# A change to a kernel

A Trainium2 kernel in raw Bass. Each change is traced through the code before it is run; then its result is given, and at the end why.

## The inputs

From the reference program:

~~~python
D_MODEL = 1024
BATCH = 1
SEQ = 256
DEPTH = 2
N_MIXERS = 2
N_META = 16
D_FF = 2816
CONV_WIDTH = 3
HEAD_DIM = 64
V_DIM = 2 * HEAD_DIM
N_HEADS = D_MODEL // (2 * HEAD_DIM)
ROT_DIM = HEAD_DIM // 4
ROPE_THETA = 500000.0
Q_BLOCK = 128
FRONT_PAD = Q_BLOCK - N_META
N_CONV_LAYERS = (DEPTH + N_MIXERS - 1) // N_MIXERS
N_ATTN_LAYERS = DEPTH // N_MIXERS
NORM_EPS = 1e-6
SUBLN_EPS = 1e-5
NEG_INF = -1e30
HGRN_HEADS = 4
HGRN_KEY = 128
HGRN_VAL = 128
HGRN_KW = HGRN_HEADS * HGRN_KEY
HGRN_VW = HGRN_HEADS * HGRN_VAL
HGRN_CHUNK = 64
POOL_WINDOWS = (2, 4, 8, 16)
POOL_GROUP = 128
POOL_WIDTH = POOL_GROUP * len(POOL_WINDOWS)
FOX_HEADS = 16
FOX_HEAD_DIM = 64
FOX_WIDTH = FOX_HEADS * FOX_HEAD_DIM
FOX_BLOCK = 128
EVEN_IN = 2 * HGRN_KW + 2 * HGRN_VW + 2 * POOL_WIDTH
EVEN_MIX = HGRN_VW + POOL_WIDTH
ODD_IN = 4 * FOX_WIDTH + FOX_HEADS
N_EVEN = (DEPTH + 1) // 2
N_ODD = DEPTH // 2
EPS = 1e-6
_drawn_inputs = setup_inputs
def setup_inputs(seed=0):
    out = dict(first_inputs(seed))
    for name, value in second_inputs(seed + 1).items():
        if name != "x":
            out[name + "_2"] = value
    return out
def setup_inputs(seed=0):
    import zlib
    import numpy as np
    out = dict(_drawn_inputs(seed))
    spreads = {}
    factors = {'attn_subln_g': 4.893,
     'ln_ffn2': 3.231,
     'norm_g_2': 5.641,
     'ada_b_2': 5.787,
     'hgrn_lb_2': 8.0,
     'hgrn_onorm_g_2': 8.0,
     'pool_scale_2': 8.0,
     'fox_b_f_2': 4.202,
     'fox_qnorm_g_2': 8.0,
     'fox_knorm_g_2': 8.0}
    for name, (base, spread) in spreads.items():
        noise = np.random.default_rng([zlib.crc32(name.encode()), seed]).standard_normal(out[name].shape)
        drawn = base * np.exp(spread * noise) if base else spread * noise
        out[name] = __import__('jax').numpy.asarray(drawn.astype(out[name].dtype))
    for name, factor in factors.items():
        out[name] = (out[name] * factor).astype(out[name].dtype)
    return out
~~~

## The kernel

This version passes the check below. Parts that the changes do not touch are left out, as marked.

~~~python
import numpy as np
import concourse.bass as bass
from concourse import mybir
from contextlib import ExitStack
F32 = mybir.dt.float32
F32R = mybir.dt.float32r
I32 = mybir.dt.int32
BF16 = mybir.dt.bfloat16
ALU = mybir.AluOpType
ACT = mybir.ActivationFunctionType
AX = mybir.AxisListType
P = 128
D = 1024
DC = D // P
META = 16
SEQ = 256
T = META + SEQ
FF = 2816
FC = FF // P
HALF = FC // 2
W8, W11 = DC * P, HALF * P
SLOTS = 4
HEADS = 8
# ... lines 24 to 30 left out
FIRST_QUAD = {}
_q = 0
for _name, _n in STAGES:
    FIRST_QUAD[_name] = _q
# ... lines 35 to 39 left out
    at = 0
# ... lines 41 to 48 left out
    return slice(META, T) if phase in REAL else slice(0, T)
def width(phase):
    return SEQ if phase in REAL else T
# ... lines 52 to 69 left out
        self.sem, self.total, self.phases, self.now = sem, 0, {}, {}
    def phase(self, name, steps, times=1):
        self.phases[name] = (self.total, steps, times)
        self.total += len(steps) * times
    def at(self, phase, step, i=0):
        base, steps, _ = self.phases[phase]
        return base + len(steps) * i + steps.index(step) + 1
    def step(self, phase, step):
        _, steps, _ = self.phases[phase]
        k = self.now.get(phase, 0)
        assert steps[k % len(steps)] == step, (phase, step, steps[k % len(steps)])
        self.now[phase] = k + 1
        return self.sem
def build(nc, w8, w11, ada_w, params_in, consts_in, masks_in, pool_w, bands_in, fl_w, x_in, out):
    ctx = ExitStack()
    with ctx:
# ... lines 86 to 89 left out
        raw = sb("raw", [P, SLOTS, W11])
        w_hi = sb("w_hi", [P, SLOTS, W11], F32R)
        w_lo = sb("w_lo", [P, SLOTS, W11], F32R)
# ... lines 93 to 96 left out
        a_hi = sb("a_hi", [P, FC, T], F32R)
        a_lo = sb("a_lo", [P, FC, T], F32R)
# ... lines 99 to 110 left out
        def part(at, n=T):
# ... lines 112 to 115 left out
        probs = part(0, 2 * (T + P + META)).rearrange("p (c k) -> p c k", c=2)
        at1, at2, atm, head_out = part(4, SEQ), arena[:, 4 * T + SEQ:4 * T + SEQ + P], part(6, SEQ), part(7, SEQ)
        ident_b, causal_b = (arena[:, 22 * T + i * 64:22 * T + i * 64 + 64].bitcast(BF16) for i in range(2))
        KA = P + META
# ... lines 120 to 148 left out
        band0 = flat_work[:, 0:4 * (P + META)].rearrange("p (g t) -> p g t", g=4)
        band1 = flat_work[:, 4 * (P + META):4 * T].rearrange("p (g t) -> p g t", g=4)
# ... lines 151 to 170 left out
        bank = [ctx.enter_context(nc.psum_tensor(f"bank{i}", [P, 512], F32)) for i in range(8)]
        STAT, ADA = bank[4], bank[5]
        raw_in = [sem(f"raw_in{s}") for s in range(SLOTS)]
        w_hi_ready, w_lo_ready, unit_done = sem("w_hi_ready"), sem("w_lo_ready"), sem("unit_done")
# ... lines 175 to 178 left out
        act, vec, pe, pool = (Steps(sem(n)) for n in ("scalar_steps", "vector_steps", "tensor_steps", "gpsimd_steps"))
# ... lines 180 to 202 left out
        ENTER_ACT = (["hi0", "sq0", "hi1", "sq1"] + [f"{a}{c + e}" for c in (2, 4, 6) for a in ("hi", "sq") for e in (0, 1)])
        ENTER_VEC = ["t0", "h0", "t1", "lo0", "h1", "t2", "lo1", "h2", "t4", "lo2", "lo3", "h4", "t6", "lo4", "lo5", "h6",
# ... lines 205 to 219 left out
        def declare_ffn(k):
            g, d = f"gu{k}", f"dn{k}"
            if k == 0:
                act.phase("pre0", [f"hi{c}" for c in range(DC)] + [f"sq{c}" for c in range(DC)])
                vec.phase("pre0", [f"lo{c}" for c in range(DC)])
            act.phase(g + "q", ["am"])
            declare_stat(f"pre{k}")
            act.phase(g + "r", ["silu0", "silu1", "hi0", "hi1"])
            vec.phase(g + "q", ["a0", "a1", "ar", "tg0", "ur0", "tg1", "ur1", "full0", "lo0", "full1", "lo1"])
            act.phase(g, ["am", "silu0", "hi0", "silu1", "hi1"], 10)
            vec.phase(g, ["tg0", "a0", "a1", "ar", "ur0", "full0", "lo0", "tg1", "ur1", "full1", "lo1"], 10)
            act.phase(d + "a", ["am"])
            act.phase(d, ["sq0", "f0", "sq1", "f1"], 4)
# ... lines 233 to 238 left out
        def declare_out1(n, res):
            act.phase(n, ["sq0", "f0", "sq1", "f1", "sq2", "f2", "sq3", "f3"], 2)
# ... lines 241 to 251 left out
        vec.phase("cin0", [a for u in range(4) for a in [f"e{u}"] + (["u0", "w20", "w10", "w00", "full0", "lo0"] if u == 2 else [])])
        for u in range(4, 4 * QUADS["cin"]):
            c = u // 3
            vec.phase(f"cin{u}", [f"e{u}"] + ([f"u{c}", f"w2{c}", f"w1{c}", f"w0{c}", f"full{c}", f"lo{c}"] if u % 3 == 2 else []))
        act.phase("conv", [f"hi{c}" for c in CH])
# ... lines 257 to 265 left out
        pool.phase("prea", ["tr0", "tr1", "tr2"])
        UNITS = SLOTS * QUADS["ain"]
        PERIODS = range(HEADS + 3)
        def head(h):
# ... lines 270 to 279 stand in the diff
                vec.phase(f"v{p}", ["v"])
            if head(p - 1):
                vec.phase(f"max{p - 1}", ["mA0", "mB0", "mA1", "mB1", "n"])
            if head(p - 2):
                vec.phase(f"full{p - 2}", ["full"])
        for p in PERIODS:
            if head(p) and p:
                act.phase(f"q{p}", ["q"])
            if p == 1:
# ... lines 289 to 294 stand in the diff
                act.phase(f"at{p - 2}", ["atm", "at1", "at2"])
                act.phase(f"osq{p - 2}", ["osq"])
            if head(p - 1):
                act.phase(f"vn{p - 1}", ["vn", "vm"])
            if head(p - 2):
                act.phase(f"on{p - 2}", ["ln", "r"])
            if head(p - 1):
                act.phase(f"e{p - 1}", ["eA0", "eB0", "eA1", "eB1"])
        pe.phase("swap0", ["pq", "pk"])
        pe.phase("prea", ["ss"])
        for p in PERIODS:
            if head(p - 1) and p > 1:
                pe.phase(f"swap{p - 1}", ["pq", "pk"])
            if head(p - 2):
                pe.phase(f"tr{p - 2}", ["tr"])
                pe.phase(f"o{p - 2}", ["o"])
            if head(p - 1):
# ... lines 312 to 317 stand in the diff
        vec.phase("mod3", ["mod"])
        vec.phase("res3", ["t0", "h0", "t1", "h1", "t2", "h2", "t4", "h4", "t6", "h6"])
        def declare_pre(n):
            act.phase(n, names([("sq", c) for c in range(DC)]) + ["ln", "r"] + names([("hi", c) for c in range(DC)]))
            pe.phase(n, names([("ss", c) for c in range(DC)]))
            vec.phase(n, ["gs"] + names(lagged("t", "lo")))
# ... lines 324 to 327 left out
        act.phase("hg2", ["sq1", "hi0", "hi1"])
# ... lines 329 to 334 left out
        for a in (0, 2):
            HG_VEC += [f"on{a}", f"full{a}", f"on{a + 1}", f"full{a + 1}", f"lo{a}", f"lo{a + 1}"]
# ... lines 337 to 356 left out
        for p in FOX_PERIODS:
# ... lines 358 to 364 left out
            if pair(p - 3):
                act.phase(f"fhi{p - 3}", ["hi"])
# ... lines 367 to 377 left out
        for p in FOX_PERIODS:
# ... lines 379 to 381 left out
            if pair(p - 3):
                vec.phase(f"flo{p - 3}", ["lo"])
# ... lines 384 to 403 left out
        vec.phase("oout", ["h0", "h1", "h2", "h3"], 2)
# ... lines 405 to 408 left out
            name, first = GAIN[phase]
            return half_g[:, first, c:c + 1] if name == "half" else par(name, first + c)
        IN_PRE = {"gu0": "pre0", "cin": "prec", "gu1": "pre1", "gu2": "pre2", "ain": "prea", "gu3": "pre3",
                  "ein": "pree", "oin": "preo"}
# ... lines 413 to 419 stand in the diff
            body(0, True, False)
            with eng.Fori(1, n - 1) as j:
                body(j, False, False)
            body(n - 1, False, True)
        block = ctx.enter_context(nc.Block())
        @block.sync
        def _(sp):
# ... lines 427 to 434 left out
            def load(stage, i):
                src, n = (w11, W11) if wide(stage) else (w8, W8)
                q = FIRST_QUAD[stage] + i
                for s in range(SLOTS):
                    if not (isinstance(i, int) and q == 0):
                        sp.wait_ge(w_lo_ready, SLOTS * q - SLOTS + s + 1)
                    sp.dma_start(raw[:, s, 0:n],
                                 src[bass.ds(unit_base(stage) + SLOTS * i + s, 1), :, :].rearrange("a p n -> (a p) n")
                                 ).then_inc(raw_in[s], 16)
# ... lines 444 to 467 left out
            sp.wait_ge(vec.sem, vec.at("oout", "h3", 0))
            sp.dma_start(out[:, 0:4, :], h[:, 0:4, META:T]).then_inc(out_done, 16)
            for s in range(SLOTS):
                sp.wait_ge(vec.sem, vec.at("oout", f"h{s}", 1))
                sp.dma_start(out[:, 4 + s, :], h[:, 4 + s, META:T]).then_inc(out_done, 16)
# ... lines 473 to 485 stand in the diff
                    if nxt:
                        split_hi(nxt, 0, s)
                else:
                    split_hi(stage, i + 1, s)
# ... lines 490 to 504 left out
            def upper(phase, c):
                ts, n = toks(phase), width(phase)
                sc.activation(x_hi[:, c, 0:n], h[:, c, ts], ACT.Copy, scale=gain(phase, c)).then_inc(act.step(phase, f"hi{c}"), 1)
# ... lines 508 to 510 left out
            def enter(phase, stage):
                for step in ENTER_ACT:
                    c = int(step[2:])
                    if step[:2] == "hi":
# ... lines 515 to 518 left out
                    if step == "sq3":
                        split_hi(stage, 0, 3)
                for s in range(SLOTS):
                    if stage == "ain" and s == 3:
                        sc.wait_ge(unit_done, SLOTS * FIRST_QUAD["ain"] + 2)
                        sc.activation(q_raw[0], bank[4][:, 0:T], ACT.Copy).then_inc(act.step("first", "q"), 1)
                        sc.activation(k_raw[0], bank[6][:, 0:T], ACT.Copy).then_inc(act.step("first", "k"), 1)
                    split_hi(stage, 1, s)
# ... lines 527 to 529 left out
            def pre(phase, ready):
# ... lines 531 to 536 left out
                for c in range(DC):
                    sc.wait_ge(vec.sem, vec.at(phase, f"t{c}"))
                    sc.activation(x_hi[:, c, 0:n], xt[:, c % 2, 0:n], ACT.Identity, bias=mod[:, l, 0, c:c + 1]
                                  ).then_inc(act.step(phase, f"hi{c}"), 1)
            def ada(phase, i):
                sc.wait_ge(ada_in, 16 * i + 16)
                for c in range(DC):
                    last = sc.activation(ada_raw[:, c, :], ada_raw[:, c, :], ACT.Copy, scale=cond[:, c:c + 1])
                last.then_inc(act.step(phase, "am"), 1)
            def ffn(k):
# ... lines 547 to 554 left out
                def upper_a(phase, p, i):
                    sc.wait_ge(vec.sem, gu_step(vec, g, f"full{p}", i))
                    sc.activation(a_hi[:, bass.ds(2 * i + p, 1), 0:n].rearrange("p a t -> p (a t)"), u_t[:, p, 0:n], ACT.Copy
                                  ).then_inc(act.step(phase, f"hi{p}"), 1)
# ... lines 559 to 562 left out
                def gu_quad(i):
                    ada(g, 12 * k + i)
                    for p in range(2):
                        split_next(g, i, 2 * p)
                        silu(g, p, i)
                        split_next(g, i, 2 * p + 1)
# ... lines 569 to 576 left out
                def dn_quad(i):
                    q = FIRST_QUAD[d] + i
                    for p in range(2):
                        o = 2 * i + p
                        split_next(d, i, 2 * p)
# ... lines 582 to 585 left out
                        sc.activation(f[:, bass.ds(o, 1), 0:n].rearrange("p a t -> p (a t)"), bank[2 * p][:, 0:n],
                                      ACT.Copy, scale=half_g[:, first, bass.ds(o, 1)]).then_inc(act.step(d, f"f{p}"), 1)
                        if not (isinstance(i, int) and i == 3 and p == 1):
                            split_next(d, i, 2 * p + 1)
                quads(d, dn_quad)
                res_norm(f"res{k}")
            def evacuate(stage, n, t0=0):
                def quad(i):
                    q = FIRST_QUAD[stage] + i
                    for s in range(SLOTS):
                        sc.wait_ge(unit_done, SLOTS * q + s + 1)
                        sc.activation(arena[:, bass.ds((SLOTS * i + s) * n, n)], bank[s][:, t0:t0 + n], ACT.Copy
                                      ).then_inc(act.step(stage, f"e{s}"), 1)
                        split_next(stage, i, s)
                quads(stage, quad)
            def out1(stage, res):
                n = width(stage)
                for i in range(2):
                    q = FIRST_QUAD[stage] + i
                    for s in range(SLOTS):
                        o = SLOTS * i + s
                        sc.wait_ge(unit_done, SLOTS * q + s + 1)
                        if o >= 2:
# ... lines 609 to 615 stand in the diff
                def quad(i):
                    for s in range(SLOTS):
                        split_next(stage, i, s)
                quad(1)
# ... lines 620 to 634 left out
            for s in range(SLOTS):
                split_hi("gu0", 0, s)
                square("pre0", 2 * s)
                square("pre0", 2 * s + 1)
            for s in range(SLOTS):
                split_hi("gu0", 1, s)
# ... lines 641 to 643 left out
            def conv_upper(c):
                sc.wait_ge(vec.sem, vec.at("cin0" if c == 0 else f"cin{3 * c + 2}", f"full{c}"))
                sc.activation(a_hi[:, c, :], arena[:, (3 * c + 1) * T:(3 * c + 2) * T], ACT.Copy).then_inc(act.step("conv", f"hi{c}"), 1)
            conv_upper(0)
            for u in range(4, SLOTS * QUADS["cin"]):
                split_next("cin", u // SLOTS, u % SLOTS)
# ... lines 650 to 657 left out
            def att_done(u):
                sc.wait_ge(unit_done, SLOTS * FIRST_QUAD["ain"] + u + 1)
            def att_split(u):
                if u >= SLOTS:
                    split_next("ain", u // SLOTS, u % SLOTS)
            def raw_q(h):
                att_done(3 * h)
                sc.activation(q_raw[h % 2], (bank[3] if h == 1 else bank[3 * h % 2])[:, 0:T], ACT.Copy
                              ).then_inc(act.step(f"q{h}", "q"), 1)
            def raw_k(h):
                att_done(3 * h + 1)
                sc.activation(k_raw[h % 2], bank[(3 * h + 1) % 2][:, 0:T], ACT.Copy).then_inc(act.step(f"k{h}", "k"), 1)
            def attn_t(h):
                sc.wait_ge(pe.sem, pe.at(f"tr{h}", "tr"))
                sc.activation(atm[0:META, :], bank[7][0:META, 0:SEQ], ACT.Copy).then_inc(act.step(f"at{h}", "atm"), 1)
                sc.activation(at1, bank[7][:, SEQ:2 * SEQ], ACT.Copy).then_inc(act.step(f"at{h}", "at1"), 1)
                sc.activation(at2, bank[3][:, 0:P], ACT.Copy).then_inc(act.step(f"at{h}", "at2"), 1)
# ... lines 675 to 677 left out
            def values(h):
                sc.wait_ge(pe.sem, pe.at(f"s{h}", "vt"))
                sc.activation(vn[:, 0:2, :].rearrange("p a v -> p (a v)"), bank[5][:, 0:2 * P], ACT.Copy
                              ).then_inc(act.step(f"vn{h}", "vn"), 1)
                sc.activation(vn[0:META, 2, :], bank[5][0:META, 2 * P:3 * P], ACT.Copy).then_inc(act.step(f"vn{h}", "vm"), 1)
# ... lines 683 to 694 left out
            def upper_out(h):
                sc.wait_ge(vec.sem, vec.at(f"full{h}", "full"))
                sc.activation(a_hi[:, h, META:T], head_out, ACT.Copy).then_inc(act.step(f"hi{h}", "hi"), 1)
            for p in PERIODS:
                u = 3 * p
                if head(p) and p:
                    raw_q(p)
                    att_split(u)
                if p == 1:
# ... lines 704 to 709 stand in the diff
                if head(p - 2):
                    attn_t(p - 2)
                if head(p):
                    att_split(u + 2)
                if head(p - 2):
                    out_square(p - 2)
                if head(p - 1):
                    values(p - 1)
                if head(p - 2):
                    out_norm(p - 2)
                if head(p - 1):
                    exps(p - 1)
            out1("aout", "resa")
            enter("pre3", "gu3")
            ffn(3)
            split_hi("ein", 0, 3)
            pre("pree", lambda c: vec.at("res3", h_step(c)))
            sc.preload_act_table(ACT.Sigmoid)
            def hg_done(v):
                sc.wait_ge(unit_done, SLOTS * FIRST_QUAD["ein"] + v + 1)
            def hg_split(v):
                split_next("ein", v // SLOTS - 1, v % SLOTS)
            def hg_evict(v):
                hg_done(v)
                func = ACT.Sigmoid if v < 4 else ACT.Copy if v < 8 else ACT.Silu
# ... lines 735 to 747 left out
            sc.activation(xt[:, :, 0:256], bank[5][:, :].rearrange("p (a b) -> p a b", a=2), ACT.Copy
                          ).then_inc(act.step("hg", "s2"), 1)
            def hg_tokens(name, j, at, src, v):
                hg_done(v)
                sc.activation(arena[:, (at + 2 * j) * SEQ:(at + 2 * j + 2) * SEQ], src[:, :], ACT.Copy
                              ).then_inc(act.step("hg", f"{name}{j}"), 1)
            def hg_pooled(j):
                sc.wait_ge(pe.sem, pe.at("hg", f"po{j}"))
                sc.activation(pool_a[:, 2 * j:2 * j + 2, :].rearrange("p a b -> p (a b)"), bank[2 + j][:, :], ACT.Copy
                              ).then_inc(act.step("hg", f"po{j}"), 1)
            def hg_upper(phase, c):
                sc.wait_ge(vec.sem, vec.at("hg", f"full{c}"))
                sc.activation(a_hi[:, c, 0:SEQ], hg[4 + c % 4], ACT.Copy).then_inc(act.step(phase, f"hi{c}"), 1)
# ... lines 761 to 794 left out
            def out2(stage):
                for i in range(2):
                    for s in range(SLOTS):
                        split_next(stage, i, s)
            out2("eout")
            pre("preo", lambda c: vec.at("eout", f"h{c % 4}", c // 4))
            sc.activation(flw_hi[:, :, :], flw[:, :, :], ACT.Copy).then_inc(act.step("fl0", "whi"), 1)
            def lower_half(u):
                sc.wait_ge(unit_done, SLOTS * FIRST_QUAD["oin"] + u + 1)
                sc.activation(fox_unit(u), fox_bank(u)[:, SEQ:2 * SEQ], ACT.Copy).then_inc(act.step(f"c{u}", "c"), 1)
# ... lines 805 to 811 left out
            def fox_probs_t(j):
                for e in range(2):
                    sc.wait_ge(pe.sem, pe.at(f"ft{j}", f"t{e}"))
                    sc.activation(probs_t[:, e, :], bank[(7, 3)[e]][:, 0:3 * P], ACT.Copy).then_inc(act.step(f"ft{j}", f"t{e}"), 1)
            def fox_values(j):
# ... lines 817 to 819 left out
                sc.activation(vn[:, 0:2, :].rearrange("p a v -> p (a v)"), bank[2][:, 0:2 * P], ACT.Copy
# ... lines 821 to 829 left out
            def fox_upper(j):
                sc.wait_ge(vec.sem, vec.at(f"ff{j}", "full"))
                sc.activation(a_hi[:, j, 0:SEQ], xt[:, 1, 0:SEQ], ACT.Copy).then_inc(act.step(f"fhi{j}", "hi"), 1)
            def fox_split_hi(u):
                split_next("oin", u // SLOTS, u % SLOTS)
# ... lines 835 to 865 left out
                    fox_split_hi(u + 2)
                if pair(p - 1):
                    fox_values(p - 1)
                    fox_exps(p - 1)
# ... lines 870 to 880 stand in the diff
                    nxt = stage_after(stage)
                    if nxt:
                        split_lo(nxt, 0, s)
                else:
                    split_lo(stage, i + 1, s)
# ... lines 886 to 893 left out
            def pre(phase):
# ... lines 895 to 900 left out
                for what, c in lagged("t", "lo"):
                    if what == "t":
                        if c >= 2:
                            own(phase, f"lo{c - 2}")
                        ve.scalar_tensor_tensor(xt[:, c % 2, 0:n], h[:, c, ts], gs[:, l, c:c + 1], r_t[:, 0:n], ALU.mult, ALU.mult
                                                ).then_inc(vec.step(phase, f"t{c}"), 1)
                    else:
                        ve.wait_ge(act.sem, act.at(phase, f"hi{c}"))
                        ve.scalar_tensor_tensor(x_lo[:, c, 0:n], xt[:, c % 2, 0:n], mod[:, l, 0, c:c + 1],
                                                x_hi[:, c, 0:n].bitcast(F32), ALU.add, ALU.subtract
                                                ).then_inc(vec.step(phase, f"lo{c}"), 1)
# ... lines 912 to 920 left out
            def lower(phase, c):
                ts, n = toks(phase), width(phase)
                ve.wait_ge(act.sem, act.at(phase, f"hi{c}"))
                ve.scalar_tensor_tensor(x_lo[:, c, 0:n], h[:, c, ts], gain(phase, c), x_hi[:, c, 0:n].bitcast(F32),
                                        ALU.mult, ALU.subtract).then_inc(vec.step(phase, f"lo{c}"), 1)
            def enter(res, phase, stage):
                ts, n = toks(phase), width(phase)
                ve.wait_ge(act.sem, act.at(res, "r"))
                for step in ENTER_VEC:
# ... lines 930 to 932 left out
                    elif step[0] == "h":
# ... lines 934 to 936 left out
                split_lo(stage, 0, 3)
# ... lines 938 to 942 left out
            def ffn(k):
# ... lines 944 to 964 left out
                def lower_a(phase, p, i):
                    at = bass.ds(2 * i + p, 1)
                    ve.wait_ge(act.sem, gu_step(act, g, f"hi{p}", i))
                    ve.tensor_tensor(a_lo[:, at, 0:n].rearrange("p a t -> p (a t)"), u_t[:, p, 0:n],
                                     a_hi[:, at, 0:n].rearrange("p a t -> p (a t)").bitcast(F32), ALU.subtract
                                     ).then_inc(vec.step(phase, f"lo{p}"), 1)
                for s in range(SLOTS):
                    split_lo(g, 1, s)
                ada(g + "q", 0, 0, act.at(g + "q", "am"))
                ve.wait_ge(act.sem, act.at(f"pre{k}s", "r"))
                ve.wait_ge(unit_done, SLOTS * FIRST_QUAD[g] + SLOTS)
# ... lines 976 to 982 left out
                def gu_quad(i):
                    q = FIRST_QUAD[g] + i
                    for p in range(2):
                        ve.wait_ge(unit_done, SLOTS * q + 2 * p + 1)
                        gate(g, p, bank[2 * p])
                        split_next(g, i, 2 * p)
# ... lines 989 to 991 left out
                        ve.wait_ge(vec.sem, gu_step(vec, g, f"lo{p}", i - 1))
                        up(g, p, bank[2 * p + 1])
                        full(g, p, i)
                        split_next(g, i, 2 * p + 1)
# ... lines 996 to 1000 left out
                def dn_quad(i):
                    for s in range(SLOTS):
                        if not (isinstance(i, int) and i == 3 and s == 3):
                            split_next(d, i, s)
# ... lines 1005 to 1007 left out
            def add_halves(stage):
                def quad(i):
                    q = FIRST_QUAD[stage] + i
                    for s in range(SLOTS):
                        part = arena[:, bass.ds((SLOTS * i + s) * SEQ, SEQ)]
                        ve.wait_ge(act.sem, act.at(stage, f"e{s}", i))
                        ve.tensor_tensor(part, part, bank[s][:, 0:SEQ], ALU.add).then_inc(vec.step(stage, f"d{s}"), 1)
                        split_next(stage, i, s)
# ... lines 1016 to 1022 stand in the diff
                             ).then_inc(vec.step("setup", "lam"), 1)
            for k, (name, first) in enumerate([("ln_ffn1", 8), ("ln_ffn2", 8), ("ln_ffn1", 24), ("ln_ffn2", 24)]):
                ve.tensor_scalar(half_g[:, k, :], par(name, first, 8), 0.5, None, ALU.mult
# ... lines 1026 to 1033 left out
            ve.tensor_tensor(lb3[:, 0, :], row[0], lbm[:, :], ALU.subtract).then_inc(vec.step("setup", "lb1"), 1)
            ve.tensor_tensor(lb3[:, 1:3, :], prm[:, PARAMS["hgrn_lb"][0] + 4:PARAMS["hgrn_lb"][0] + 12].rearrange("p (r c) -> p r c", r=2),
                             lbm[:, :].unsqueeze(1).broadcast_to([P, 2, 4]), ALU.subtract).then_inc(vec.step("setup", "lb2"), 1)
# ... lines 1037 to 1047 left out
            ve.tensor_tensor(neg_lam[:, :], lam_exp[:, 1:2], lam_exp[:, 0:1], ALU.subtract).then_inc(vec.step("setup", "lamd"), 1)
# ... lines 1049 to 1052 left out
            for s in range(SLOTS):
                split_lo("gu0", 0, s)
# ... lines 1055 to 1071 left out
            def conv_lower(phase, c):
                ve.wait_ge(act.sem, act.at("conv", f"hi{c}"))
                ve.tensor_tensor(a_lo[:, c, :], arena[:, (3 * c + 1) * T:(3 * c + 2) * T], a_hi[:, c, :].bitcast(F32),
                                 ALU.subtract).then_inc(vec.step(phase, f"lo{c}"), 1)
            for s in range(SLOTS):
                split_lo("cin", 1, s)
            ve.wait_ge(act.sem, act.at("precs", "r"))
            ve.wait_ge(unit_done, SLOTS * FIRST_QUAD["cin"] + SLOTS)
# ... lines 1080 to 1084 left out
            for u in range(SLOTS, SLOTS * QUADS["cin"]):
                ve.wait_ge(unit_done, SLOTS * FIRST_QUAD["cin"] + u + 1)
# ... lines 1087 to 1089 left out
                split_next("cin", u // SLOTS, u % SLOTS)
# ... lines 1091 to 1100 left out
            for s in range(SLOTS):
                split_lo("ain", 1, s)
# ... lines 1103 to 1109 left out
            def att_split(u):
                if u >= SLOTS:
                    split_next("ain", u // SLOTS, u % SLOTS)
            def rope(h):
                b = h % 2
                qr, qx = q_raw[b][:, META:T], q_x[:, 0:SEQ]
                ve.wait_ge(act.sem, act.at(*((f"k{h}", "k") if h else ("first", "k"))))
                ve.tensor_tensor(q_rot[b][:, 0:SEQ], qr, cos_r[:, META:T], ALU.mult).then_inc(vec.step(f"rope{h}", "qc"), 1)
                ve.tensor_tensor(k_rot[b], k_raw[b], cos_r, ALU.mult).then_inc(vec.step(f"rope{h}", "kc"), 1)
                ve.wait_ge(pe.sem, pe.at(f"swap{h}", "pk"))
                ve.tensor_tensor(qx, bank[5][:, 0:SEQ], sin_r[:, META:T], ALU.mult).then_inc(vec.step(f"rope{h}", "qx"), 1)
# ... lines 1121 to 1125 left out
            def value(h):
                ve.wait_ge(unit_done, SLOTS * FIRST_QUAD["ain"] + 3 * h + 3)
# ... lines 1128 to 1138 left out
            def softmax(h):
                r = small[:, 24:28]
                ve.wait_ge(act.sem, act.at(f"e{h}", "eB1"))
                ve.reciprocal(r, small[:, 16:20]).then_inc(vec.step(f"soft{h}", "r"), 1)
                own(f"soft{h}", "r")
                ve.tensor_scalar(r[:, 2:4], r[:, 2:4], neg_lam[:, :], None, ALU.mult).then_inc(vec.step(f"soft{h}", "l"), 1)
                own(f"soft{h}", "l")
                for b, (at, n) in enumerate(((0, KA), (KA, T))):
                    e0, e1 = probs[:, 0, at:at + n], probs[:, 1, at:at + n]
                    ve.tensor_scalar(e1, e1, r[:, 2 + b:3 + b], None, ALU.mult).then_inc(vec.step(f"soft{h}", "bA" if b == 0 else "bB"), 1)
                    own(f"soft{h}", "bA" if b == 0 else "bB")
                    ve.scalar_tensor_tensor(e0, e0, r[:, b:b + 1], e1, ALU.mult, ALU.add
                                            ).then_inc(vec.step(f"soft{h}", "aA" if b == 0 else "aB"), 1)
            def full_out(h):
                ve.wait_ge(act.sem, act.at(f"on{h}", "r"))
                if h:
                    own(f"lo{h - 1}", "lo")
                ve.scalar_tensor_tensor(head_out, bank[3][:, P:P + SEQ], sub_g[:, :], r_t[:, 0:SEQ], ALU.mult, ALU.mult
                                        ).then_inc(vec.step(f"full{h}", "full"), 1)
            def lower_out(h):
# ... lines 1159 to 1172 stand in the diff
                    att_split(u + 1)
                    value(p)
                    att_split(u + 2)
                if head(p - 1):
                    maxima(p - 1)
                if head(p - 2):
# ... lines 1179 to 1181 left out
            evac_out1("aout")
# ... lines 1183 to 1186 left out
            for c in (0, 1, 2, 4, 6):
                normed("res3", c, SEQ)
                added("res3", c, slice(META, T), SEQ)
            split_lo("ein", 0, 3)
# ... lines 1191 to 1194 left out
            def hg_split(v):
                split_next("ein", v // SLOTS - 1, v % SLOTS)
# ... lines 1197 to 1268 left out
            def hg_out(a):
                ve.wait_ge(act.sem, act.at(f"hn{a // 2}", "r"))
                e = (a % 2) * SEQ
                own("hg", f"lo{4 + a}")
# ... lines 1273 to 1276 left out
            def hg_lower(phase, c):
                ve.wait_ge(act.sem, act.at(phase, f"hi{c}"))
                ve.tensor_tensor(a_lo[:, c, 0:SEQ], hg[4 + c % 4], a_hi[:, c, 0:SEQ].bitcast(F32), ALU.subtract
                                 ).then_inc(vec.step("hg", f"lo{c}"), 1)
# ... lines 1281 to 1300 left out
            def out2(stage, l):
                for i in range(2):
                    q = FIRST_QUAD[stage] + i
                    for s in range(SLOTS):
                        split_next(stage, i, s)
                        c = SLOTS * i + s
                        ve.wait_ge(unit_done, SLOTS * q + s + 1)
                        ve.scalar_tensor_tensor(h[:, c, META:T], out1_bank(stage, i, s)[:, 0:SEQ], mod[:, l, 2, c:c + 1],
                                                h[:, c, META:T], ALU.mult, ALU.add).then_inc(vec.step(stage, f"h{s}"), 1)
# ... lines 1310 to 1312 left out
            ve.tensor_tensor(flw_lo[:, :, :], flw[:, :, :], flw_hi[:, :, :].bitcast(F32), ALU.subtract).then_inc(vec.step("fl0", "wlo"), 1)
# ... lines 1314 to 1318 left out
            def fox_split_lo(u):
                split_next("oin", u // SLOTS, u % SLOTS)
            z, nz, az = (pool_a[0:16, i, :] for i in range(3))
            ls, cum, ncum = (pool_b[0:16, i, :] for i in (1, 0, 3))
            for u in range(GATES):
# ... lines 1324 to 1332 left out
                if u == 4:
                    ve.wait_ge(act.sem, act.at("fl", "ln"))
                    ve.scalar_tensor_tensor(ls, z, 0.0, pool_b[0:16, 0, :], ALU.min, ALU.subtract).then_inc(vec.step("cum", "logf"), 1)
# ... lines 1336 to 1377 left out
            def fox_lower(j):
                ve.wait_ge(act.sem, act.at(f"fhi{j}", "hi"))
                ve.tensor_tensor(a_lo[:, j, 0:SEQ], xt[:, 1, 0:SEQ], a_hi[:, j, 0:SEQ].bitcast(F32), ALU.subtract
                                 ).then_inc(vec.step(f"flo{j}", "lo"), 1)
# ... lines 1382 to 1468 left out
        def _(te):
            def product(dst, s, w, rhs_hi, rhs_lo, first, last):
                a = w * P
                te.matmul(dst, w_hi[:, s, a:a + P], rhs_hi, start=first, stop=False)
                te.matmul(dst, w_hi[:, s, a:a + P], rhs_lo, start=False, stop=False)
                return te.matmul(dst, w_lo[:, s, a:a + P], rhs_hi, start=False, stop=last)
# ... lines 1475 to 1518 left out
            def first_quad(phase, stage, n, dsts=(bank[4], bank[6], bank[7])):
                q = FIRST_QUAD[stage]
                te.wait_ge(w_lo_ready, SLOTS * q + 3)
                def lower(k):
                    te.wait_ge(vec.sem, vec.at(phase, f"lo{k}"))
# ... lines 1524 to 1527 left out
                for k in range(DC):
                    te.wait_ge(act.sem, act.at(phase, f"hi{k}"))
                    for s in range(3):
                        te.matmul(dsts[s][:, 0:n], w_hi[:, s, k * P:(k + 1) * P], x_hi[:, k, 0:n], start=k == 0, stop=False)
                        te.matmul(dsts[s][:, 0:n], w_lo[:, s, k * P:(k + 1) * P], x_hi[:, k, 0:n], start=False, stop=False)
# ... lines 1533 to 1537 left out
            def second_quad(phase, stage, n, free):
                q = FIRST_QUAD[stage] + 1
# ... lines 1540 to 1549 left out
            def later_quads(stage, n, free):
                def quad(i):
                    q = FIRST_QUAD[stage] + i
# ... lines 1553 to 1565 left out
            def lo_ready(phase):
                return lambda k: (vec.sem, vec.at(phase, f"lo{k}"))
            def ada(k, units):
                for i in units:
# ... lines 1570 to 1579 left out
            def ffn(k):
# ... lines 1581 to 1585 left out
                def dn_quad(i):
                    q = FIRST_QUAD[d] + i
                    for s in range(SLOTS):
                        te.wait_ge(w_lo_ready, SLOTS * q + s + 1)
                        p = s // 2
                        if isinstance(i, int) and i == 0:
                            if s == 0:
                                te.wait_ge(vec.sem, vec.at(g, "lo0", 9))
                            if s == 1:
                                te.wait_ge(vec.sem, vec.at(g, "lo1", 9))
                        elif s % 2 == 0:
# ... lines 1597 to 1599 left out
                        for kk in range(HALF):
                            kc = HALF * (s % 2) + kk
                            last = product(bank[2 * p][:, 0:n], s, kk, a_hi[:, kc, 0:n], a_lo[:, kc, 0:n],
# ... lines 1603 to 1614 left out
            def out1(stage, res_, ready=None, k_ready=None):
                project(stage, width(stage), a_hi, a_lo, lambda s, i: (act.sem, act.at(stage, f"f{s}", i)),
# ... lines 1617 to 1623 left out
            for s, dst in enumerate((bank[4], bank[6], bank[7], bank[3])):
                te.wait_ge(w_lo_ready, s + 1)
                for k in range(DC):
                    if s == 0:
                        te.wait_ge(vec.sem, vec.at("pre0", f"lo{k}"))
                    last = product(dst[:, 0:T], s, k, x_hi[:, k, 0:T], x_lo[:, k, 0:T], k == 0, k == DC - 1)
# ... lines 1630 to 1635 left out
            for u in range(8, SLOTS * QUADS["cin"]):
                te.wait_ge(w_lo_ready, SLOTS * FIRST_QUAD["cin"] + u + 1)
                te.wait_ge(*cin_free(u - 4))
                unit("cin", bank[u % SLOTS], u % SLOTS, T)
            out1("cout", "resc", k_ready=lambda k: (vec.sem, vec.at("cin0" if k == 0 else f"cin{3 * k + 2}", f"lo{k}")))
# ... lines 1641 to 1645 left out
            def ain_unit(u):
                te.wait_ge(w_lo_ready, SLOTS * FIRST_QUAD["ain"] + u + 1)
# ... lines 1648 to 1654 left out
            def swapped(h):
# ... lines 1656 to 1660 left out
                te.matmul(bank[5][:, 0:SEQ], con("ropeswap"), q_raw[h % 2][:, META:T], start=True, stop=True
# ... lines 1662 to 1664 left out
            def scores(h):
# ... lines 1666 to 1677 left out
                te.transpose(bank[5][:, 0:P], v_t[b][:, META:KA], ident)
                te.transpose(bank[5][:, P:2 * P], v_t[b][:, KA:T], ident)
                te.transpose(bank[5][0:META, 2 * P:3 * P], v_t[b][:, 0:META], ident).then_inc(pe.step(f"s{h}", "vt"), 1)
            def attn_t(h):
                te.wait_ge(vec.sem, vec.at(f"soft{h}", "aB"))
                if h:
                    te.wait_ge(vec.sem, vec.at(f"full{h - 1}", "full"))
                a, b = probs[:, 0, 0:KA], probs[:, 0, KA:KA + T]
                te.transpose(bank[7][0:META, 0:P], a[:, 0:META], ident)
                te.transpose(bank[7][0:META, P:SEQ], b[:, 0:META], ident)
                te.transpose(bank[7][:, SEQ:SEQ + P], a[:, META:KA], ident)
                te.transpose(bank[7][:, SEQ + P:2 * SEQ], b[:, META:KA], ident)
                te.transpose(bank[3][:, 0:P], b[:, KA:T], ident).then_inc(pe.step(f"tr{h}", "tr"), 1)
            def head_sum(h):
                te.wait_ge(act.sem, act.at(f"at{h}", "at2"))
                te.wait_ge(act.sem, act.at(f"vn{h}", "vm"))
                dst = bank[3][:, P:P + SEQ]
                te.matmul(dst, vn[0:META, 2, :], atm[0:META, :], start=True, stop=False)
                te.matmul(dst, vn[:, 0, :], at1, start=False, stop=False)
                te.matmul(dst[:, P:SEQ], vn[:, 1, :], at2, start=False, stop=True).then_inc(pe.step(f"o{h}", "o"), 1)
# ... lines 1698 to 1704 stand in the diff
                    te.wait_ge(vec.sem, vec.at(f"lo{k}", "lo"))
                    for s in units:
                        last = product(out1_bank("aout", 0, s)[:, 0:SEQ], s, k, a_hi[:, k, META:T], a_lo[:, k, META:T],
# ... lines 1708 to 1713 stand in the diff
            te.wait_ge(pool.sem, pool.at("prea", "tr2"))
            te.matmul(bank[4][:, 0:T], ones[:, :], sq8[:, 0, :], start=True, stop=True).then_inc(pe.step("prea", "ss"), 1)
            ain_unit(5)
            scores(0)
            for p in range(2, HEADS):
# ... lines 1719 to 1721 left out
                attn_t(p - 2)
# ... lines 1723 to 1726 left out
            last = HEADS - 1
            swapped(last)
            te.wait_ge(vec.sem, vec.at(f"v{last}", "v"))
            aout_part((0, 1), range(0, 5))
            attn_t(last - 1)
            te.wait_ge(vec.sem, vec.at(f"rope{last}", "kx"))
            aout_part((2,), range(0, 5))
            head_sum(last - 1)
# ... lines 1735 to 1754 stand in the diff
                    last.then_inc(unit_done, 1)
                res_last("resa", act.at("aout", "sq3", 1))
            aout_last()
            first_quad("pre3", "gu3", SEQ)
# ... lines 1759 to 1761 left out
            def hg_unit(v):
                te.wait_ge(w_lo_ready, SLOTS * FIRST_QUAD["ein"] + v + 1)
# ... lines 1764 to 1766 left out
            def hg_tokens(dst, v, blk):
                te.wait_ge(w_lo_ready, SLOTS * FIRST_QUAD["ein"] + v + 2)
# ... lines 1769 to 1771 left out
                for k in range(DC):
                    ks = slice(k * P, (k + 1) * P)
                    te.matmul(out_, x_hi[:, k, ts], w_hi[:, s:s + 2, ks], start=k == 0, stop=False)
                    te.matmul(out_, x_lo[:, k, ts], w_hi[:, s:s + 2, ks], start=False, stop=False)
                    last = te.matmul(out_, x_hi[:, k, ts], w_lo[:, s:s + 2, ks], start=False, stop=k == DC - 1)
# ... lines 1777 to 1791 left out
            def hg_pooled(j):
                te.wait_ge(act.sem, act.at("hg", f"eu{j}"))
                for e in range(2):
                    g = 2 * j + e
                    dst = bank[2 + j][:, e * SEQ:(e + 1) * SEQ]
                    u0, u1 = (hg[16 + 2 * j + blk][:, e * P:(e + 1) * P] for blk in range(2))
                    te.matmul(dst[:, 0:P + META], u0, band0[:, g, :], start=True, stop=False)
                    te.matmul(dst[:, P:P + META], u1, band1[:, g, 0:META], start=False, stop=True)
                    last = te.matmul(dst[:, P + META:SEQ], u1, band1[:, g, META:P], start=True, stop=True)
# ... lines 1801 to 1824 left out
            def eout_part(units, chunks):
                for s in units:
                    te.wait_ge(w_lo_ready, SLOTS * FIRST_QUAD["eout"] + s + 1)
                for k in chunks:
                    te.wait_ge(vec.sem, vec.at("hg", f"lo{k}"))
                    for s in units:
                        last = product(out1_bank("eout", 0, s)[:, 0:SEQ], s, k, a_hi[:, k, 0:SEQ], a_lo[:, k, 0:SEQ],
# ... lines 1832 to 1871 left out
            for s in range(SLOTS):
                te.wait_ge(w_lo_ready, SLOTS * FIRST_QUAD["eout"] + SLOTS + s + 1)
                if s == 3:
                    te.wait_ge(vec.sem, vec.at("eout", "h0", 0))
                for k in range(DC):
                    last = product(out1_bank("eout", 1, s)[:, 0:SEQ], s, k, a_hi[:, k, 0:SEQ], a_lo[:, k, 0:SEQ], k == 0, k == DC - 1)
                last.then_inc(unit_done, 1)
            pre("preo")
            def fox_project(u):
                te.wait_ge(w_lo_ready, SLOTS * FIRST_QUAD["oin"] + u + 1)
# ... lines 1882 to 1886 left out
            def fox_first():
                te.wait_ge(w_lo_ready, SLOTS * FIRST_QUAD["oin"] + 3)
                for k in range(DC):
                    te.wait_ge(vec.sem, vec.at("preo", f"lo{k}"))
# ... lines 1891 to 1932 left out
            def oout_part(units, pairs):
                for s in units:
                    te.wait_ge(w_lo_ready, SLOTS * FIRST_QUAD["oout"] + s + 1)
                for k in pairs:
                    te.wait_ge(vec.sem, vec.at(f"flo{k}", "lo"))
# ... lines 1938 to 1978 left out
            for s in range(SLOTS):
                te.wait_ge(w_lo_ready, SLOTS * FIRST_QUAD["oout"] + SLOTS + s + 1)
                if s == 3:
                    te.wait_ge(vec.sem, vec.at("oout", "h0", 0))
# ... lines 1983 to 2090 left out
~~~

## The check

Each version is built for the chip and then run in the instruction-level simulator with its race detector on. The run must end, and the outputs must be finite and agree with the reference within bounds. A version can fail by a data race, a semaphore race, a deadlock, NaN or inf, wrong values, a read of memory that it has not written, or a refusal by the build. The simulator fills memory that was never written with NaN and refuses most reads of bytes that still belong to an earlier tile.

## Change 1, to the kernel above

~~~diff
--- before.py
+++ after.py
@@ -270,10 +270,12 @@
             return 0 <= h < HEADS
         vec.phase("att", ["ib", "cb", "cr", "sr"])
         for p in PERIODS:
+            if head(p - 2):
+                vec.phase(f"soft{p - 2}", ["r", "l", "bA", "aA", "bB", "aB"])
             if head(p - 3):
                 vec.phase(f"lo{p - 3}", ["lo"])
-            if head(p - 2):
-                vec.phase(f"soft{p - 2}", ["r", "l", "bA", "aA", "bB", "aB"])
+            if p == HEADS + 1:
+                vec.phase("early", ["lo0", "lo1"])
             if head(p - 1):
                 vec.phase(f"rope{p - 1}", ["qc", "kc", "qx", "kx", "qs", "ks"])
             if head(p):
@@ -289,6 +291,8 @@
                 act.phase("preas", ["ln", "r"])
             if head(p - 3):
                 act.phase(f"hi{p - 3}", ["hi"])
+            if p == HEADS + 1:
+                act.phase("early", ["hi0", "hi1"])
             if head(p) and p:
                 act.phase(f"k{p}", ["k"])
             if head(p - 2):
@@ -312,6 +316,8 @@
                 pe.phase(f"s{p - 1}", ["s0", "s1", "vt"])
             if head(p - 2):
                 pe.phase(f"oss{p - 2}", ["oss"])
+            if p == HEADS:
+                pe.phase("early", ["u0", "u1"])
         declare_out1("aout", "resa")
         declare_enter("pre3")
         declare_ffn(3)
@@ -413,7 +419,9 @@
         def out1_bank(stage, i, s):
             if stage == "eout":
                 return bank[((6, 7, 0, 1), (2, 3, 5, 6))[i][s]]
-            if stage in ("aout", "oout"):
+            if stage == "aout":
+                return bank[((0, 1, 2, 5), (4, 6, 3, 7))[i][s]]
+            if stage == "oout":
                 return bank[((0, 1, 2, 5), (3, 6, 7, 0))[i][s]]
             return bank[s]
         def one_behind(eng, n, body):
@@ -473,13 +481,13 @@
             sp.wait_ge(out_done, 16 * 5)
         @block.scalar
         def _(sc):
-            def split_hi(stage, i, s):
+            def split_hi(stage, i, s, a=0):
                 n = W11 if wide(stage) else W8
                 q = FIRST_QUAD[stage] + i
                 sc.wait_ge(raw_in[s], 16 * q + 16)
                 if not (isinstance(i, int) and q == 0):
                     sc.wait_ge(unit_done, SLOTS * q - SLOTS + s + 1)
-                sc.activation(w_hi[:, s, 0:n], raw[:, s, 0:n], ACT.Copy).then_inc(w_hi_ready, 1)
+                sc.activation(w_hi[:, s, a:n], raw[:, s, a:n], ACT.Copy).then_inc(w_hi_ready, 1)
             def split_next(stage, i, s):
                 if isinstance(i, int) and i == QUADS[stage] - 1:
                     nxt = stage_after(stage)
@@ -609,7 +617,9 @@
                             sc.wait_ge(pool.sem, pool.at(stage, f"add{o - 2}"))
                         sc.activation(sq[:, o % 2, 0:n], out1_bank(stage, i, s)[:, 0:n], ACT.Square).then_inc(act.step(stage, f"sq{s}"), 1)
                         sc.activation(f[:, o, 0:n], out1_bank(stage, i, s)[:, 0:n], ACT.Copy, scale=gain(res, o)).then_inc(act.step(stage, f"f{s}"), 1)
-                        if o < 7:
+                        if stage == "aout" and o < 2:
+                            split_hi(stage, 1, s, 6 * P)
+                        elif o < 7:
                             split_next(stage, i, s)
                 res_norm(res)
             def split_quads(stage, after=None):
@@ -704,6 +714,11 @@
                     token_norm("prea", bank[4])
                 if head(p - 3):
                     upper_out(p - 3)
+                if p == HEADS + 1:
+                    for s in range(2):
+                        sc.wait_ge(raw_in[s], 16 * (FIRST_QUAD["aout"] + 1) + 16)
+                        sc.wait_ge(pe.sem, pe.at("early", f"u{s}"))
+                        sc.activation(w_hi[:, s, 0:6 * P], raw[:, s, 0:6 * P], ACT.Copy).then_inc(act.step("early", f"hi{s}"), 1)
                 if head(p) and p:
                     raw_k(p)
                     att_split(u + 1)
@@ -870,11 +885,11 @@
             out2("oout")
         @block.vector
         def _(ve):
-            def split_lo(stage, i, s):
+            def split_lo(stage, i, s, a=0):
                 n = W11 if wide(stage) else W8
                 q = FIRST_QUAD[stage] + i
                 ve.wait_ge(w_hi_ready, SLOTS * q + s + 1)
-                ve.tensor_tensor(w_lo[:, s, 0:n], raw[:, s, 0:n], w_hi[:, s, 0:n].bitcast(F32), ALU.subtract
+                ve.tensor_tensor(w_lo[:, s, a:n], raw[:, s, a:n], w_hi[:, s, a:n].bitcast(F32), ALU.subtract
                                  ).then_inc(w_lo_ready, 1)
             def split_next(stage, i, s):
                 if isinstance(i, int) and i == QUADS[stage] - 1:
@@ -1016,7 +1031,10 @@
                 quads(stage, quad)
             def evac_out1(stage):
                 for o in range(7):
-                    split_next(stage, o // SLOTS, o % SLOTS)
+                    if stage == "aout" and o < 2:
+                        split_lo(stage, 1, o, 6 * P)
+                    else:
+                        split_next(stage, o // SLOTS, o % SLOTS)
             ve.wait_ge(params_in_, 16)
             lam = PARAMS["lam"][0]
             ve.tensor_tensor(lam_pair[:, :], prm[:, lam:lam + 3:2], prm[:, lam + 1:lam + 4:2], ALU.mult
@@ -1159,14 +1177,22 @@
                 ve.wait_ge(act.sem, act.at(f"hi{h}", "hi"))
                 ve.tensor_tensor(a_lo[:, h, META:T], head_out, a_hi[:, h, META:T].bitcast(F32), ALU.subtract
                                  ).then_inc(vec.step(f"lo{h}", "lo"), 1)
+            EARLY = 6 * P
+            def early_lo(s):
+                ve.wait_ge(act.sem, act.at("early", f"hi{s}"))
+                ve.tensor_tensor(w_lo[:, s, 0:EARLY], raw[:, s, 0:EARLY], w_hi[:, s, 0:EARLY].bitcast(F32), ALU.subtract
+                                 ).then_inc(vec.step("early", f"lo{s}"), 1)
             for p in PERIODS:
                 u = 3 * p
+                if head(p - 2):
+                    softmax(p - 2)
                 if head(p):
                     att_split(u)
                 if head(p - 3):
                     lower_out(p - 3)
-                if head(p - 2):
-                    softmax(p - 2)
+                if p == HEADS + 1:
+                    early_lo(0)
+                    early_lo(1)
                 if head(p - 1):
                     rope(p - 1)
                 if head(p):
@@ -1698,7 +1724,12 @@
             def square_sum(h):
                 te.wait_ge(act.sem, act.at(f"osq{h}", "osq"))
                 te.matmul(bank[7][:, 0:SEQ], ones[:, :], sq[:, 0, 0:SEQ], start=True, stop=True).then_inc(pe.step(f"oss{h}", "oss"), 1)
-            def aout_part(units, heads):
+            def early_part(s, heads):
+                te.wait_ge(vec.sem, vec.at("early", f"lo{s}"))
+                te.wait_ge(act.sem, act.at(f"e{HEADS - 1}", "eB1"))
+                for k in heads:
+                    product(out1_bank("aout", 1, s)[:, 0:SEQ], s, k, a_hi[:, k, META:T], a_lo[:, k, META:T], k == 0, False)
+            def aout_part(units, heads, step=None):
                 for s in units:
                     te.wait_ge(w_lo_ready, SLOTS * FIRST_QUAD["aout"] + s + 1)
                 for k in heads:
@@ -1708,6 +1739,8 @@
                                        k == 0, k == DC - 1)
                         if k == DC - 1:
                             last.then_inc(unit_done, 1)
+                        if step:
+                            last.then_inc(pe.step(step, f"u{s}"), 1)
             te.wait_ge(tables_in, 80)
             swapped(0)
             ain_unit(4)
@@ -1735,20 +1768,23 @@
             scores(last)
             square_sum(last - 1)
             te.wait_ge(act.sem, act.at(f"vn{last}", "vm"))
+            aout_part((0, 1), range(5, 6), "early")
             aout_part((3,), range(0, 6))
-            aout_part((0, 1, 2), range(5, 6))
+            aout_part((2,), range(5, 6))
+            attn_t(last)
             aout_part((0, 1, 2, 3), range(6, 7))
-            attn_t(last)
             head_sum(last)
+            early_part(0, range(0, 3))
             square_sum(last)
+            early_part(0, range(3, 6))
+            early_part(1, range(0, 6))
             aout_part((0, 1, 2, 3), range(7, 8))
             def aout_last():
                 for s in range(SLOTS):
                     te.wait_ge(w_lo_ready, SLOTS * FIRST_QUAD["aout"] + SLOTS + s + 1)
-                    if s == 3:
-                        te.wait_ge(act.sem, act.at("aout", "f0", 0))
-                    for k in range(DC):
+                    for k in range(DC) if s >= 2 else (6, 7):
                         if s == 3 and k == 5:
+                            te.wait_ge(act.sem, act.at("aout", "f0", 1))
                             res_most("resa", pool.at("aout", "add6"))
                         last = product(out1_bank("aout", 1, s)[:, 0:SEQ], s, k, a_hi[:, k, META:T], a_lo[:, k, META:T],
                                        k == 0, k == DC - 1)
~~~

### Trace

**1. The hunks, in order.**
- vec phases: `soft{p-2}` moves before `lo{p-3}`. A phase "early" (lo0, lo1) is added at p = 9.
- act phases: "early" (hi0, hi1) at p = 9, after `hi6`.
- pe phases: "early" (u0, u1) at p = 8, after `oss6`.
- `out1_bank`: the second quad of aout goes from banks 3,6,7,0 to 4,6,3,7. The oout banks are kept.
- `split_hi` and `split_lo` gain a start column `a`. aout units o = 0, 1 split only from column 768.
- ACT and DVE get early splits of columns 0:768 of slots 0 and 1. softmax moves ahead of `att_split(u)` and `lower_out`.
- PE gets `early_part`, u0/u1 increments, an earlier `attn_t(7)`, and a shorter `aout_last` with a different wait.

**2. Do the declared orders match execution?** `Steps.at` counts by declaration, so a mismatch would move every wait.
- DVE at p = 9 runs softmax(7), lower_out(6), early_lo(0), early_lo(1), then the rest of head 7. The declaration reads soft7, lo6, early. At p = 2..8 soft precedes lo in both.
- ACT at p = 9 runs upper_out(6), early hi0, hi1, attn_t(7). The declaration reads hi6, early, at7.
- PE runs scores(7), square_sum(6), then `aout_part((0, 1), range(5, 6), "early")`. With the single head 5 this gives u0 then u1. After it come tr7, o7, oss7. The declaration reads s7, oss6, early, then tr7, o7, oss7.
- All three agree. No matmul there gets two increments, because k = 5 is not DC - 1.

**3. May ACT overwrite w_hi[:, 0:2, 0:768] while quad 0 is still in use?** Slot s holds chunk k at columns 128k. Chunks 0..4 of slots 0 and 1 are used by `aout_part((0, 1), range(0, 5))`, and chunk 5 by the part that raises u0 and u1. The Trainium skill's TensorE page says matmuls complete in program order, so u{s} covers every reader of columns 0:768. Chunks 6 and 7 lie at 768:1024 and are untouched. The old `split_lo` read of w_hi is covered as well, since PE waited for `w_lo_ready` before using the slot.

**4. Is raw the right quad, and is it kept long enough?** ACT waits `raw_in[s]` at 16*(FIRST_QUAD["aout"]+1)+16. The sync load of that quad waits for `w_lo_ready` of aout quad 0 slot s. Those splits come from att_split(20..23), in periods 6 and 7. The next load into raw[s] waits for `w_lo_ready` of aout quad 1, which is raised only by `split_lo(stage, 1, o, 6 * P)`. That instruction follows early_lo(s) on DVE, and early_lo waited on ACT's read. What the sync queue does between its loads is in lines left out.

**5. w_lo 0:768 and the tails.** early_lo waits for act "early" hi{s}, which is behind u{s}, so the PE reads of w_lo are finished too. The tail split waits `unit_done` for aout quad 0 unit s, then writes 768:1024 and raises `w_hi_ready` once. The DVE tail raises `w_lo_ready` once. Both counts stay at four per quad, and later formulas hold. n is W8 = 1024, so a:n is 256 columns. Early and tail splits together cover all 1024.

**6. Are banks 4 and 6 free for early_part?** It waits `e7`/"eB1", the last ACT exponent of the last head. maxima(7) on DVE must come before those exponents, and transposes and sums use banks 3, 5 and 7. The score banks are in lines left out, but no scores follow head 7. Slot 0 starts bank 4 with k == 0, and slot 1 starts bank 6. Between that and `aout_last` PE writes bank 7 (square_sum) and banks 0, 1, 2, 5 (head 7). No other start flag reaches 4 or 6, so the has_written bits survive until chunks 6 and 7 are added with start false.

**7. Are all chunks of quad 1 summed?** Slot 0 gets 0..2 and 3..5 early, slot 1 gets 0..5 early, and both get `(6, 7)` last. Slots 2 and 3 take range(DC). Heads 0..5 of a_hi and a_lo are ready through the earlier `lo` waits. The sum is complete, with stop at k = 7.

**8. Does the statistics matmul hit bank 4 too soon?** STAT is bank[4], now also the destination of aout unit 4. The wait `act.at("aout", "f0", 1)` stands before `res_most`. f0 is the last listed ACT read of bank 4 for o = 4, after sq0. ACT can reach it, as unit 4's `unit_done` was raised before s = 3. The removed wait on f0 of quad 0 protected bank 0, which quad 1 no longer writes.

**9. Banks 3 and 7 for units 6 and 7.** Bank 3 held head 7's output, read by ACT's square and by `full_out`. Bank 7 held its square sum, read by on7. aout_part for head 7 waits `lo7`, which is behind full7, on7 and hi7. Both are free. Later first_quad("pre3") writes 4, 6 and 7: it waits act pre3 hi{k}, and ACT's strict FIFO puts f3 of quad 1 ahead of that. sq3 alone would not have covered f3, but the hi wait does.

**10. Does moving softmax lose an order?** softmax(h) waits `e{h}`/"eB1". exps(h) comes after tr{h-1} on the ACT side, so the previous use of r and probs is past. It touches small 24:28 and probs, about 832 columns of arena. head_out is at part 7, and full_out still waits `own(f"lo{h - 1}", "lo")`. `attn_t` on PE no longer has lo{h-1} behind its soft wait, but it reads only probs and writes banks 7 and 3, the latter under the full{h-1} wait. For h = 0 there is no full wait. Bank 3's reader is ACT q1, which precedes e0 in period 1 and is therefore covered by soft0.

**11. Earlier attn_t(7).** It needs soft7 and full6. full6 is in period 8 on DVE, and soft7 now precedes lo6, so neither depends on later PE work. ACT's at7 follows hi6 in its queue, and the DVE read of head_out is not overwritten by at1, at2 or atm.

**12. Is there a circular wait?** ACT at p = 9 waits raw_in, u0, u1, all ahead of attn_t(7) on PE. PE's aout_part(6) needs lo6, which needs only hi6. head_sum(7) needs at7, after ACT's early splits. early_part(0) needs early lo0, which needs hi0. square_sum(7) stands before the rest of the early work and needs osq7, which needs o7. lo7 needs oss7, already issued. `aout_last` slot 0 needs the tail split, which needs unit_done of quad 0. Every chain runs backwards.

**13. Operand rules.** The new ACT copies go from SBUF float32 to float32r, and the DVE subtraction has the old form with shorter columns. Both inputs start at partition 0. Matmul outputs are 256 fp32 columns within one bank.

**14. Weighing.** No fault was found. The riskiest access is the early overwrite of w_hi columns 0:768 while chunks 6 and 7 are still pending. It is closed by `sc.wait_ge(pe.sem, pe.at("early", f"u{s}"))`. Next is STAT in bank 4, closed by the f0 wait. Some doubt remains over left-out score, ain and sync lines. The forecast is a pass.

Verdict before the run: it passes the check (chance of passing: 86 in 100).

### Result

The version passed the check.

## Why change 1 passed

A near version deadlocked:

~~~text
DeadlockException: Deadlock detected!
simulate(): machine quiescent with 22 timeline(s) still parked — deadlock:
  core 0 I-10797: parked on SemWait { wait: SyncWait { sync_type: semaphore, id: 117, ant_name: Some("vector_steps"), wait_mode: sem_ge_imm, wait_value: Some(709), wait_reg: None }, receive_overhead_ns: 29 }
  core 0 I-2455: parked on SemWait { wait: SyncWait { sync_type: semaphore, id: 118, ant_name: Some("tensor_steps"), wait_mode: sem_ge_imm, wait_value: Some(75), wait_reg: None }, receive_overhead_ns: 8 }
[cut]
~~~

From that version to this one (the hunks that bear on the fault; 6 others are left out):

~~~diff
--- before.py
+++ after.py
@@ -715,4 +715,9 @@
                 if head(p - 3):
                     upper_out(p - 3)
+                if p == HEADS + 1:
+                    for s in range(2):
+                        sc.wait_ge(raw_in[s], 16 * (FIRST_QUAD["aout"] + 1) + 16)
+                        sc.wait_ge(pe.sem, pe.at("early", f"u{s}"))
+                        sc.activation(w_hi[:, s, 0:6 * P], raw[:, s, 0:6 * P], ACT.Copy).then_inc(act.step("early", f"hi{s}"), 1)
                 if head(p) and p:
                     raw_k(p)
@@ -730,9 +735,4 @@
                 if head(p - 1):
                     exps(p - 1)
-                if p == HEADS:
-                    for s in range(2):
-                        sc.wait_ge(raw_in[s], 16 * (FIRST_QUAD["aout"] + 1) + 16)
-                        sc.wait_ge(pe.sem, pe.at("early", f"u{s}"))
-                        sc.activation(w_hi[:, s, 0:7 * P], raw[:, s, 0:7 * P], ACT.Copy).then_inc(act.step("early", f"hi{s}"), 1)
             out1("aout", "resa")
             enter("pre3", "gu3")
@@ -1187,11 +1187,11 @@
                 if head(p - 2):
                     softmax(p - 2)
-                if p == HEADS + 1:
-                    early_lo(0)
-                    early_lo(1)
                 if head(p):
                     att_split(u)
                 if head(p - 3):
                     lower_out(p - 3)
+                if p == HEADS + 1:
+                    early_lo(0)
+                    early_lo(1)
                 if head(p - 1):
                     rope(p - 1)
@@ -1740,5 +1740,5 @@
                         if k == DC - 1:
                             last.then_inc(unit_done, 1)
-                        if step and k == DC - 2:
+                        if step:
                             last.then_inc(pe.step(step, f"u{s}"), 1)
             te.wait_ge(tables_in, 80)
@@ -1769,19 +1769,19 @@
             square_sum(last - 1)
             te.wait_ge(act.sem, act.at(f"vn{last}", "vm"))
-            aout_part((3,), range(0, 5))
-            aout_part((0, 1), range(5, 7), "early")
-            aout_part((2, 3), range(5, 7))
+            aout_part((0, 1), range(5, 6), "early")
+            aout_part((3,), range(0, 6))
+            aout_part((2,), range(5, 6))
             attn_t(last)
+            aout_part((0, 1, 2, 3), range(6, 7))
+            head_sum(last)
             early_part(0, range(0, 3))
-            head_sum(last)
-            early_part(0, range(3, 5))
             square_sum(last)
-            early_part(0, range(5, 7))
-            early_part(1, range(0, 7))
+            early_part(0, range(3, 6))
+            early_part(1, range(0, 6))
             aout_part((0, 1, 2, 3), range(7, 8))
             def aout_last():
                 for s in range(SLOTS):
                     te.wait_ge(w_lo_ready, SLOTS * FIRST_QUAD["aout"] + SLOTS + s + 1)
-                    for k in range(DC) if s >= 2 else (7,):
+                    for k in range(DC) if s >= 2 else (6, 7):
                         if s == 3 and k == 5:
                             te.wait_ge(act.sem, act.at("aout", "f0", 1))
~~~

The easiest break is a cycle among three in-order queues around head 6. ACT's early split waits `pe.at("early", f"u{s}")`. That step is raised by `aout_part((0, 1), range(5, 6), "early")`, which needs lo5 and not lo6. lo5 needs hi5, which ACT issues one period earlier, and the vn7 wait just before this part on PE is also met by ACT's period 8. The split also stands after `upper_out(p - 3)`, so hi6 is ahead of it, and on DVE `lower_out` precedes `early_lo(0)`.

In the near version u{s} was raised only at `k == DC - 2`, inside `range(5, 7)`, so it needed lo6. ACT waited for u0 at the end of period 8, before `upper_out(6)` in period 9. lo6 needs hi6, which was queued behind that wait. DVE's `early_lo(0)` also stood before `lower_out(6)`, a second way round the same ring.

The message shows one wait on `vector_steps` for 709 and one on `tensor_steps` for 75. These are likely PE waiting for lo6 and ACT waiting for u0; the message does not name the steps. The rule comes from the code: a wait must not need a step that stands later on its own queue. The Trainium skill's PSUM page supports it, calling the ScalarE and VectorE queues strict FIFO.

On a chip. No chip run of this version is shown, and a pass in the simulator leaves that open.

The trace in hindsight. The forecast was right. Step 12 decided it, with steps 2 and 3. It placed u0 and u1 ahead of `attn_t(7)` but did not spell out what u{s} itself needs: lo5, then hi5 of period 8.

Step 12 is false in one phrase: "needs lo6, which needs only hi6". DVE also has `softmax(7)` ahead of `lower_out(6)`, and it waits for e7's eB1. `exps(7)` is in ACT's period 8 and `scores(7)` precedes this part on PE, so no ring closes.

Step 4 leaned on left-out sync lines and step 6 on the unprinted score banks. The pass settles those doubts for the simulator only.

To carry over. When part of a weight split is pulled forward across engines, follow each new wait to the step it needs, and check that this step's own inputs are not issued later on the waiting queue.
